# A change to a kernel

A Trainium2 kernel in Tile. Each change is traced through the code before it is run; then its result is given, and at the end why.

## The inputs

From the reference program:

~~~python
D_MODEL = 1024
BATCH = 1
SEQ = 2048
DEPTH = 1
CHUNK = 64
N_MIXERS = 3
PLE_DIM = 256
D_FF = 4 * D_MODEL
NORM_EPS = 1e-6
SSM_GROUP = 16
SSM_GROUPS = D_MODEL // SSM_GROUP
SSM_STATE = 64
DT_MIN = 1e-3
DT_MAX = 1e-1
CONV_WIDTH = 3
FOX_HEAD_DIM = 64
FOX_HEADS = D_MODEL // FOX_HEAD_DIM
Q_BLOCK = 128
N_SSM_LAYERS = len(range(0, DEPTH, N_MIXERS))
N_CONV_LAYERS = len(range(1, DEPTH, N_MIXERS))
N_FOX_LAYERS = len(range(2, DEPTH, N_MIXERS))
kernel_name = "interleaved_s5_shortconv_fox_trunk"
_drawn_inputs = setup_inputs
def setup_inputs(seed: int = 0) -> dict:
    key = jax.random.key(seed)
    ks = jax.random.split(key, 26)
    f32 = jnp.float32
    nrm = lambda k, shape, s: jax.random.normal(k, shape, f32) * s
    gain = lambda k, shape: 1.0 + 0.05 * jax.random.normal(k, shape, f32)
    ns, nc, nf = N_SSM_LAYERS, N_CONV_LAYERS, N_FOX_LAYERS
    G, P, H = SSM_GROUPS, SSM_STATE, SSM_GROUP
    lam_im_init = jnp.broadcast_to(jnp.arange(P, dtype=f32) * math.pi, (ns, G, P))
    return {
        "x": nrm(ks[0], (BATCH, SEQ, D_MODEL), 1.0),
        "p": nrm(ks[1], (DEPTH, BATCH, SEQ, PLE_DIM), 1.0),
        "norm_mix": gain(ks[2], (DEPTH, D_MODEL)),
        "norm_ffn": gain(ks[3], (DEPTH, D_MODEL)),
        "norm_ple": gain(ks[4], (DEPTH, D_MODEL)),
        "norm_final": gain(ks[5], (D_MODEL,)),
        "ssm_lam_re": -0.5 + 0.01 * jax.random.normal(ks[6], (ns, G, P), f32),
        "ssm_lam_im": lam_im_init + 0.01 * jax.random.normal(ks[7], (ns, G, P), f32),
        "ssm_log_dt": jax.random.uniform(ks[8], (ns, G), f32, math.log(DT_MIN), math.log(DT_MAX)),
        "ssm_b_re": nrm(ks[9], (ns, G, P, H), (2 * H) ** -0.5),
        "ssm_b_im": nrm(ks[10], (ns, G, P, H), (2 * H) ** -0.5),
        "ssm_c_re": nrm(ks[11], (ns, G, H, P), (2 * P) ** -0.5),
        "ssm_c_im": nrm(ks[12], (ns, G, H, P), (2 * P) ** -0.5),
        "ssm_d": nrm(ks[13], (ns, D_MODEL), 1.0),
        "ssm_w_glu": nrm(ks[14], (ns, D_MODEL, 2 * D_MODEL), D_MODEL ** -0.5),
        "conv_w_in": nrm(ks[15], (nc, D_MODEL, 3 * D_MODEL), D_MODEL ** -0.5),
        "conv_w": nrm(ks[16], (nc, CONV_WIDTH, D_MODEL), CONV_WIDTH ** -0.5),
        "conv_w_out": nrm(ks[17], (nc, D_MODEL, D_MODEL), D_MODEL ** -0.5),
        "fox_w_in": nrm(ks[18], (nf, D_MODEL, 3 * D_MODEL + FOX_HEADS), D_MODEL ** -0.5),
        "fox_b_f": 3.0 + 0.5 * jax.random.normal(ks[19], (nf, FOX_HEADS), f32),
        "fox_w_out": nrm(ks[20], (nf, D_MODEL, D_MODEL), D_MODEL ** -0.5),
        "mlp_w1": nrm(ks[21], (DEPTH, D_MODEL, D_FF), D_MODEL ** -0.5),
        "mlp_w2": nrm(ks[22], (DEPTH, D_FF, D_MODEL), D_FF ** -0.5),
        "ple_w": nrm(ks[23], (DEPTH, PLE_DIM, D_MODEL), PLE_DIM ** -0.5),
        "ple_gate_w": nrm(ks[24], (DEPTH, D_MODEL, D_MODEL), D_MODEL ** -0.5),
    }
def setup_inputs(seed=0):
    import zlib
    import numpy as np
    out = dict(_drawn_inputs(seed))
    spreads = {}
    factors = {'norm_mix': 2.73,
     'norm_ple': 26.102,
     'ssm_lam_re': 64.0,
     'ssm_log_dt': 2.669,
     'ssm_b_re': 10.042,
     'ssm_b_im': 9.838,
     'ssm_c_re': 3.74,
     'ssm_c_im': 10.011}
    for name, (base, spread) in spreads.items():
        noise = np.random.default_rng([zlib.crc32(name.encode()), seed]).standard_normal(out[name].shape)
        drawn = base * np.exp(spread * noise) if base else spread * noise
        out[name] = __import__('jax').numpy.asarray(drawn.astype(out[name].dtype))
    for name, factor in factors.items():
        out[name] = (out[name] * factor).astype(out[name].dtype)
    return out
~~~

## The kernel

This version passes the check below. Parts that the changes do not touch are left out, as marked.

~~~python
import math
from contextlib import ExitStack
import concourse.bass as bass
import concourse.tile as tile
from concourse import mybir
from concourse.masks import make_identity
from concourse._compat import with_exitstack
F32 = mybir.dt.float32
F32R = mybir.dt.float32r
I32 = mybir.dt.int32
AF = mybir.ActivationFunctionType
ALU = mybir.AluOpType
PSUM = bass.MemoryType.PSUM
DRAM = bass.MemoryType.DRAM
P = 128
L = 2048
D = 1024
G = 64
H = 16
S = 64
T = 8
C = 128
HALF = T * C
KT = D // P
DFF = 4 * D
PLE = 256
EPS = 1e-6
NOCT = 8
MAGIC = 12582912.0
SHARED = ("xl", "xn", "ym")
MANUAL = {mybir.EngineType.PE, mybir.EngineType.DVE, mybir.EngineType.Pool, mybir.EngineType.Activation}
# ... lines 32 to 55 left out
):
    nc = tc.nc
    pe, dve, act, pool, sp = nc.tensor, nc.vector, nc.scalar, nc.gpsimd, nc.sync
    xv = x[0].rearrange("(b c t) d -> b c t d", b=2, t=T)
    ov = out[0].rearrange("(b c t) d -> b c t d", b=2, t=T)
    pv = p[0, 0].rearrange("(b c t) d -> b c t d", b=2, t=T)
    def tt(o, a, b, op):
        return dve.tensor_tensor(out=o, in0=a, in1=b, op=op)
    def mul(o, a, b):
        return tt(o, a, b, ALU.mult)
    def add(o, a, b):
        return tt(o, a, b, ALU.add)
    def sub(o, a, b):
        return tt(o, a, b, ALU.subtract)
    def ts(o, a, s1, op0, s2=None, op1=None):
        if s2 is None:
            return dve.tensor_scalar(out=o, in0=a, scalar1=s1, scalar2=None, op0=op0)
        return dve.tensor_scalar(out=o, in0=a, scalar1=s1, scalar2=s2, op0=op0, op1=op1)
    def stt(o, a, s, b, op0, op1):
        return dve.scalar_tensor_tensor(out=o, in0=a, scalar=s, in1=b, op0=op0, op1=op1)
    def f32(ap):
        return ap.bitcast(F32)
    const = ctx.enter_context(tc.tile_pool(name="const", bufs=1))
    small = ctx.enter_context(tc.tile_pool(name="small", bufs=2))
    actp = ctx.enter_context(tc.tile_pool(name="actp", bufs=32))
    ps_tp = ctx.enter_context(tc.tile_pool(name="ps_tp", bufs=2, space=PSUM))
    ps_s5 = ctx.enter_context(tc.tile_pool(name="ps_s5", bufs=2, space=PSUM))
    sums0 = ExitStack()
    ps_x = sums0.enter_context(tc.tile_pool(name="ps_x", bufs=2, space=PSUM))
    ps_mm = None
    wp = ctx.enter_context(tc.tile_pool(name="wp", bufs=11, side="right"))
    dram = ctx.enter_context(tc.tile_pool(name="dram", bufs=1, space=DRAM))
    w_d = dram.tile([NOCT, P, 8 * P], F32, name="w_d")
    v_d = dram.tile([NOCT, P, 8 * P], F32, name="v_d")
    k_d = dram.tile([G, H, 15 * H], F32, name="k_d")
    y_d = dram.tile([KT, P, T, C], F32, name="y_d")
    pp_d = dram.tile([2, T, P, D], F32, name="pp_d")
    ident = const.tile([P, P], F32, name="ident")
    make_identity(nc, ident)
    al = const.tile([P, 8, NOCT, 2, 2, 4], F32, name="al")
    carry = const.tile([P, 2, 32], F32, name="carry")
    dve.memset(carry, 0.0)
    g_ffn = const.tile([P, KT], F32, name="g_ffn")
    g_ple = const.tile([P, KT], F32, name="g_ple")
    def rstd_steps(ss, n, name, res):
        v = small.tile([P, T], F32, tag="rs_v", name=f"v_{name}")[:, :n]
        ts(v, ss, 1.0 / D, ALU.mult, EPS, ALU.add)
        yield
        h = small.tile([P, T], I32, tag="rs_h", name=f"h_{name}")[:, :n]
        ts(h, v.bitcast(I32), 1, ALU.logical_shift_right)
        yield
        hf = small.tile([P, T], F32, tag="rs_f", name=f"hf_{name}")[:, :n]
        dve.tensor_copy(out=hf, in_=h)
        yield
        yi = small.tile([P, T], I32, tag="rs_i", name=f"yi_{name}")[:, :n]
# ... lines 111 to 113 left out
        for k in range(3):
            q = small.tile([P, T], F32, tag="rs_q", name=f"q{k}_{name}")[:, :n]
# ... lines 116 to 119 left out
            y2 = small.tile([P, T], F32, tag=f"rs_y{k}", name=f"y{k}_{name}", bufs=4 if k == 2 else 2)[:, :n]
# ... lines 121 to 125 left out
    def rstd_of(ss, n, name):
        res = []
        for _ in rstd_steps(ss, n, name, res):
            pass
        return res[0]
    def stat_loads(hb):
        tiles = []
        for t in range(T):
            for k in range(2):
                tl = actp.tile([P, 512], F32, tag="act", name=f"xld_{hb}_{t}_{k}")
                sp.dma_start(out=tl, in_=xv[hb, :, t, k * 512:(k + 1) * 512])
                tiles.append((t, k, tl))
        return tiles
    def stat_squares(hb, tiles, ss=None):
        if ss is None:
            ss = small.tile([P, 2, T], F32, tag="ss", name=f"ss_{hb}", bufs=1)
        for t, k, tl in tiles:
            act.activation(tl, tl, AF.Square, accum_out=ss[:, k, t:t + 1])
        return ss
    def stat_steps(hb, ss, res):
        s1 = small.tile([P, T], F32, tag="s1", name=f"s1_{hb}")
        add(s1, ss[:, 0], ss[:, 1])
        yield
        yield from rstd_steps(s1[:, :], T, f"x{hb}", res)
    s5 = ExitStack()
    par = s5.enter_context(tc.tile_pool(name="par", bufs=1, side="right"))
    tmp = ExitStack()
    pr0 = tmp.enter_context(tc.tile_pool(name="pr0", bufs=1, side="right"))
    ldt = pr0.tile([P, G], F32, name="ldt")
    sp.dma_start(out=ldt, in_=log_dt[0].partition_broadcast(P))
    lamn = pr0.tile([G, 2, 2, S], F32, name="lamn")
    for d in range(2):
        sp.dma_start(out=lamn[:, 0, d], in_=lam_re[0])
        sp.dma_start(out=lamn[:, 1, d], in_=lam_im[0])
    bn = [pr0.tile([G, S, H], F32, name=f"bn{i}") for i in range(2)]
    cn = [pr0.tile([G, H, S], F32, name=f"cn{i}") for i in range(2)]
    gmix = pr0.tile([G, H], F32, name="gmix")
    sp.dma_start(out=gmix, in_=norm_mix[0].rearrange("(g h) -> g h", h=H))
    for i, b in enumerate((b_re, b_im)):
        sp.dma_start(out=bn[i], in_=b[0])
        pool.tensor_tensor(out=bn[i], in0=bn[i], in1=gmix[:].unsqueeze(1).broadcast_to([G, S, H]), op=ALU.mult)
    for i, c in enumerate((c_re, c_im)):
        sp.dma_start(out=cn[i], in_=c[0])
    dn = pr0.tile([H, 2, 4, 32], F32, name="dn")
    pool.memset(dn, 0.0)
    sp.dma_start(out=dn[:, 0, :, 0:H], in_=d_skip[0].rearrange("(j q h) -> j q h", q=4, h=H))
    sp.dma_start(out=dn[:, 1, :, 0:H], in_=norm_mix[0].rearrange("(j q h) -> j q h", q=4, h=H))
    gn = pr0.tile([KT, 2, P], F32, name="gn")
    sp.dma_start(out=gn[:, 0], in_=norm_ffn[0].rearrange("(k q) -> k q", q=P))
    sp.dma_start(out=gn[:, 1], in_=norm_ple[0].rearrange("(k q) -> k q", q=P))
    xs0 = stat_loads(0)
    sgn = pr0.tile([P, 1], F32, name="sgn")
    pool.memset(sgn[0:S], 1.0)
    pool.memset(sgn[S:P], -1.0)
    zpad = pr0.tile([P, KT, 7 * H], F32, name="zpad")
# ... lines 181 to 183 left out
    def ptile(name, shape=(P, G), dt=F32):
        return pr0.tile(list(shape), dt, name=name)
    startup = ExitStack()
    startup.enter_context(tc.manual_schedule(engines={mybir.EngineType.Activation}))
    tpl = ps_tp.tile([P, 2, G], F32, tag="tp", name="tp_lam")
# ... lines 189 to 194 left out
    z1 = par.tile([P, G + 1, H], F32, name="z1")
    z2 = par.tile([P, G, H], F32, name="z2")
    y1 = par.tile([P, G, H], F32, name="y1")
    y2 = par.tile([P, G, H], F32, name="y2")
    def turned(above, below, hh, nm, pool_=None, tag="s5"):
        if pool_ is None:
            ps = ps_x.tile([P, 2, 8, G], F32, tag="x", name=f"bc_{nm}_{hh}")[:, 0]
        else:
            ps = pool_.tile([P, 8, G], F32, tag=tag, name=f"bc_{nm}_{hh}")
        for h in range(8):
            for half, src in enumerate((above, below)):
                if half:
                    pe.matmul(ps[S:P, h], src(hh * 8 + h), ident[0:G, 0:G], start=True, stop=True)
                else:
                    pe.transpose(out=ps[0:S, h], in_=src(hh * 8 + h), identity=ident[0:G, 0:G])
        return ps[:, :].rearrange("p h g -> p g h")
# ... lines 211 to 286 left out
    pw_r = par.tile([P, 9, G], F32, name="pw_r")
    pw_i = par.tile([P, 9, G], F32, name="pw_i")
# ... lines 289 to 319 left out
    zt = pr0.tile([P, G, H], F32, name="zt")
# ... lines 321 to 328 left out
    tps = ps_tp.tile([P, 64], F32, tag="tp", name="tp_small")
# ... lines 330 to 343 left out
    dg = par.tile([P, H, H], F32, name="dg")
# ... lines 345 to 349 left out
    for lo, n in ((1, 1), (2, 2), (4, 4)):
        q1 = pr0.tile([P, 4, G], F32, tag="q1", name=f"q1_{lo}", bufs=2)[:, :n]
        q2 = pr0.tile([P, 4, G], F32, tag="q2", name=f"q2_{lo}", bufs=2)[:, :n]
        q3 = pr0.tile([P, 4, G], F32, tag="q3", name=f"q3_{lo}", bufs=2)[:, :n]
        q4 = pr0.tile([P, 4, G], F32, tag="q4", name=f"q4_{lo}", bufs=2)[:, :n]
# ... lines 355 to 363 left out
    sq = small.tile([P, 2, NOCT, 4], F32, name="sq", bufs=1)
# ... lines 365 to 371 left out
    def decay_steps():
        for k in range(7):
            re, im = al[:, k, :, 0, 0], al[:, k, :, 1, 0]
            mul(sq[:, 0], re, re)
            yield
            mul(sq[:, 1], im, im)
            yield
            ri = al[:, k + 1, :, 1, 1]
            mul(ri, re, im)
            yield
            tt(al[:, k + 1, :, 0], sq[:, 0].unsqueeze(2).broadcast_to([P, NOCT, 2, 4]),
               sq[:, 1].unsqueeze(2).broadcast_to([P, NOCT, 2, 4]), ALU.subtract)
            yield
            for r_ in range(2):
                ts(al[:, k + 1, :, 1, r_], ri, 2.0 - 4 * r_, ALU.mult)
                yield
    startup.close()
    tmp.close()
    beside = []
    def tick(n=None):
        for _ in range(n or TICK):
            if beside:
                g = beside.pop(0)
                if next(g, StopIteration) is not StopIteration:
                    beside.append(g)
    W_DVE, V_DVE = (0, 1), (0, 2, 4, 6)
    TICK = 4
    class Octet:
        def __init__(self, o, hb, sb, nb, rstd, sink):
            self.o, self.hb, self.sb, self.nb, self.rstd, self.sink = o, hb, sb, nb, rstd, sink
            self.g0, self.nm = 8 * o, f"{hb}_{o}"
        def tile(self, name, shape, tag=None):
            tag = tag or name
            if self.hb == 0 and tag in SHARED:
                return wp.tile(list(shape), F32, tag="w", name=f"{name}_{self.nm}")
            return self.sb.tile(list(shape), F32, tag=tag, name=f"{name}_{self.nm}", bufs=self.nb.get(tag, 1))
        def load(self):
            self.xl = self.tile("xl", (P, T, P))
            sp.dma_start(out=self.xl, in_=xv[self.hb, :, :, self.o * P:(self.o + 1) * P])
        def norm(self, by_dve=False):
            o, xl = self.o, self.xl
            self.xn = self.tile("xn", (P, 8, T, H))
            for t in range(T):
                o_, i_, r_ = self.xn[:, :, t], xl[:, t].rearrange("p (g h) -> p g h", h=H), self.rstd[0][:, t:t + 1]
                if by_dve:
                    ts(o_, i_, r_, ALU.mult)
                else:
                    act.activation(o_, i_, AF.Copy, scale=r_)
            if self.hb:
                self.wm = self.tile("wm", (P, 8, P))
                sp.dma_start(out=self.wm[:].rearrange("p g m -> p (g m)"), in_=w_d[o])
        def turn(self):
            self.u = self.tile("u", (P, 8, C))
            for k in range(2):
                ps = ps_tp.tile([P, 4, C], F32, tag="tp", name=f"tpu_{self.nm}_{k}")
                for j in range(4):
                    pe.transpose(out=ps[:, j], in_=self.xn[:, 4 * k + j].rearrange("p t h -> p (t h)"),
                                 identity=ident)
                act.copy(self.u[:, 4 * k:4 * k + 4], ps)
        def powers(self, pw, sl):
            return pw[:, sl, self.g0:self.g0 + 8].rearrange("p k g -> p g k").unsqueeze(3).broadcast_to([P, 8, 8, H])
        def spread(self, z):
            return z[:, self.g0:self.g0 + 8].unsqueeze(2).broadcast_to([P, 8, 8, H])
        def outer(self, name, sl, za, zb, on_pool):
            eng = pool if on_pool else dve
            a_ = self.tile(name, (P, 8, 8, H))
            n = 4 if on_pool else 8
            for j in range(0, 8, n):
                js = slice(j, j + n)
                b_ = self.tile(f"{name}b{j}", (P, n, 8, H), tag="pa" if on_pool else "tm")
# ... lines 442 to 448 left out
            return a_
        def make_w(self):
            self.gm = self.outer("gm", slice(7, None, -1), z1, z2, self.o not in W_DVE)
        def turn_w(self):
            self.wm = self.gm[:].rearrange("p g s h -> p g (s h)")
            for k in range(2):
                ps = ps_tp.tile([P, 4, P], F32, tag="tp", name=f"tpw_{self.nm}_{k}")
                for j in range(4):
                    pe.transpose(out=ps[:, j], in_=self.gm[:, 4 * k + j].rearrange("p s h -> p (s h)"), identity=ident)
                act.copy(self.wm[:, 4 * k:4 * k + 4], ps)
            sp.dma_start(out=w_d[self.o], in_=self.wm.rearrange("p g m -> p (g m)"))
        def make_v(self):
            o, g0 = self.o, self.g0
            if self.hb:
                self.vm = self.tile("vm", (P, 8, 8, H))
                sp.dma_start(out=self.vm[:].rearrange("p g k h -> p (g k h)"), in_=v_d[o])
            else:
                self.vm = self.outer("vm", slice(1, 9), y1, y2, o not in V_DVE)
                sp.dma_start(out=v_d[o], in_=self.vm[:].rearrange("p g k h -> p (g k h)"))
        def make_k(self):
            kp = ps_s5.tile([P, 2, P], F32, tag="s5", name=f"kp_{self.nm}")
# ... lines 470 to 479 left out
            if self.o % 2 == 0:
                self.kt = self.sb.tile([P, 4, P], F32, tag="kt", name=f"kt_{self.nm}", bufs=1)
# ... lines 482 to 485 left out
        def place_k(self):
            o, g0 = self.o, self.g0
            if self.hb == 0:
# ... lines 489 to 494 left out
                mm = self.sb.tile([P, 16, P], F32, tag="mm", name=f"mm_{self.nm}", bufs=1)
                a.mm, self.mm = mm[:, 0:8], mm[:, 8:16]
            else:
                n = 8
                mm = self.mm = self.tile("mm", (P, 8, P))
# ... lines 500 to 503 left out
        def sums(self):
            if self.hb == 0:
                self.xs = ps_x.tile([P, 2, 4, C], F32, tag="x", name=f"xs_{self.nm}")
# ... lines 507 to 512 left out
            self.xs = self.tile("xs", (P, 2, 4, C))
            for e in range(2):
                ps = ps_s5.tile([P, 4, C], F32, tag="s5", name=f"s{e}_{self.nm}")
# ... lines 516 to 519 left out
        def scan(self):
            xs, o, i0 = self.xs, self.o, 4 * self.o
            tm = self.tile("tm", (P, 16 * (C // 2)))
            def amul(k, src, n):
                t_ = tm[:, :16 * n].rearrange("p (a n) -> p a n", n=n)
                a_ = al[:, k, o].rearrange("p a r i -> p (a r i)").unsqueeze(2).broadcast_to([P, 16, n])
                s_ = src.rearrange("p r i c -> p (r i) c").unsqueeze(1).broadcast_to([P, 2, 8, n])
                mul(t_, a_, s_)
                t4 = tm[:, :16 * n].rearrange("p (a r i n) -> p a r i n", a=2, r=2, i=4)
                return t4[:, 0], t4[:, 1, ::-1]
            for k in range(6 if self.hb else 7):
                l = 1 << k
                t1, t2 = amul(k, xs[:, :, :, l - 1::2 * l], C // (2 * l))
                yield
                dst = xs[:, :, :, 2 * l - 1::2 * l]
                add(dst, dst, t1)
                yield
                add(dst, dst, t2)
                yield
            cr = carry[:, :, i0:i0 + 4].unsqueeze(3)
            if self.hb == 0:
                for k in range(5, -1, -1):
                    l = 1 << k
                    t1, t2 = amul(k, xs[:, :, :, 2 * l - 1:C - 1:2 * l], C // (2 * l) - 1)
                    yield
                    dst = xs[:, :, :, 3 * l - 1::2 * l]
                    add(dst, dst, t1)
                    yield
                    add(dst, dst, t2)
                    yield
                return
            self.es = es = self.tile("es", (P, 2, 4, C))
            e0 = es[:, :, :, 0:1]
            pool.tensor_copy(out=e0, in_=cr)
            for k in range(6, -1, -1):
                l = 1 << k
                t1, t2 = amul(k, es[:, :, :, 0::2 * l], C // (2 * l))
                yield
                dst = es[:, :, :, l::2 * l]
                add(dst, t1, xs[:, :, :, l - 1::2 * l])
                yield
                add(dst, dst, t2)
                yield
        def stack(self):
            xs = self.xs
            if self.hb:
                dd = xs[:].rearrange("p r i c -> p (r i c)").rearrange("p (i e c) -> p i e c", i=4, e=2)
                for e in range(2):
                    for c in range(2):
                        act.copy(dd[c * S:(c + 1) * S, :, e], self.es[e * S:(e + 1) * S, c])
                self.dd = [dd[:, i, e] for i in range(4) for e in range(2)]
                return
            dd = [self.tile(f"dd{e}", (P, 4, C)) for e in range(2)]
            copy = (lambda o_, i_: dve.tensor_copy(out=o_, in_=i_)) if self.o % 2 else act.copy
            for e in range(2):
                (dve if self.o % 2 else pool).memset(dd[e][:, :, 0:1], 0.0)
                for c in range(2):
                    copy(dd[e][c * S:(c + 1) * S, :, 1:], xs[e * S:(e + 1) * S, c, :, 0:C - 1])
            copy(carry[:, :, 4 * self.o:4 * self.o + 4].unsqueeze(3), xs[:, :, :, C - 1:C])
            self.dd = [dd[e][:, i] for i in range(4) for e in range(2)]
        def outs(self):
            self.ym = self.tile("ym", (P, T, P), tag="xn" if self.hb else "ym")
            for k in range(2):
                ps = ps_s5.tile([P, 4, T, H], F32, tag="s5", name=f"y_{self.nm}_{k}")
                for j in range(4):
                    gl = 4 * k + j
                    o_ = ps[:, j].rearrange("p t h -> p (t h)")
                    pe.matmul(out=o_, lhsT=self.dd[gl], rhs=self.vm[:, gl].rearrange("p k h -> p (k h)"),
                              start=True, stop=False)
                    pe.matmul(out=o_, lhsT=self.u[:, gl], rhs=self.mm[:, gl], start=False, stop=True)
                act.activation(self.ym[:, :, 64 * k:64 * k + 64].rearrange("p t (g h) -> p g t h", h=H), ps,
                               AF.Gelu_apprx_tanh)
        def back(self):
            for k in range(2):
                ps = ps_tp.tile([P, 4, C], F32, tag="tp", name=f"tpy_{self.nm}_{k}")
                for j in range(4):
                    pe.transpose(out=ps[:, j], in_=self.ym[:, 4 * k + j], identity=ident)
                self.sink(self.o, k, ps[:].rearrange("p t c -> p (t c)"))
        def outs_turned(self):
            ym = self.tile("ym", (P, 8, C), tag="xn")
            for k in range(2):
                ps = ps_mm.tile([P, 4, C], F32, tag="mm", name=f"y_{self.nm}_{k}")
                for j in range(4):
                    gl = 4 * k + j
                    pe.matmul(out=ps[:, j], lhsT=self.vm[:, gl].rearrange("p k h -> p (k h)"), rhs=self.dd[gl],
                              start=True, stop=False)
                    pe.matmul(out=ps[:, j], lhsT=self.mm[:, gl], rhs=self.u[:, gl], start=False, stop=True)
                act.activation(ym[:, 4 * k:4 * k + 4], ps, AF.Gelu_apprx_tanh)
            yv = y_d[self.o].rearrange("(g h) t c -> t h g c", h=H)
            for t in range(T):
                pool.dma_start(out=yv[t], in_=ym[t * H:(t + 1) * H])
    def together(gens, *at):
        gens, n, at = list(gens), 0, list(at)
        while gens:
            gens = [g for g in gens if next(g, StopIteration) is not StopIteration]
            n += 1
            while at and at[0][0] <= n:
                at.pop(0)[1]()
    ah, al_ = {}, {}
    def new_act(kt, th, nm):
        ah[kt, th] = actp.tile([P, 512], F32R, tag="act", name=f"ah_{nm}_{kt}_{th}")
        al_[kt, th] = actp.tile([P, 512], F32R, tag="act", name=f"al_{nm}_{kt}_{th}")
        return ah[kt, th], al_[kt, th]
    def split(h_, l_, src):
        act.copy(h_, src)
        sub(l_, src, f32(h_))
    lows = []
    def sink0(kt, th, ps):
        h_, l_ = new_act(kt, th, "y0")
        act.copy(h_, ps)
        lows.append(lambda: sub(l_[:], ps, f32(h_[:])))
    def low(n):
        for _ in range(min(n, len(lows))):
            lows.pop(0)()
    class Ple:
        wh, wl, raw = {}, {}, {}
        def __init__(self, hb, th):
            self.hb, self.th, self.nm = hb, th, f"{hb}_{th}"
            self.last = (hb, th) == (1, 1)
        @classmethod
        def load_weights(cls):
            for k in range(2):
                for dh in range(2):
                    cls.raw[k, dh] = actp.tile([P, 512], F32, tag="act", name=f"plw_{k}_{dh}")
                    sp.dma_start(out=cls.raw[k, dh], in_=ple_w[0, k * P:(k + 1) * P, dh * 512:(dh + 1) * 512])
        @classmethod
        def weights(cls):
            for i, raw in cls.raw.items():
                cls.wh[i] = actp.tile([P, 512], F32R, tag="act", name="plwh_%d_%d" % i)
                cls.wl[i] = actp.tile([P, 512], F32R, tag="act", name="plwl_%d_%d" % i)
                act.copy(cls.wh[i], raw)
        @classmethod
        def weights_rest(cls):
            for i, raw in cls.raw.items():
                pool.tensor_tensor(out=cls.wl[i], in0=raw, in1=f32(cls.wh[i][:]), op=ALU.subtract)
        def tiles(self, name, dt=F32):
            if self.last:
                t = wp.tile([P, 2, 512], dt, tag="w", name=f"{name}_{self.nm}")
                return [t[:, k] for k in range(2)]
            return [actp.tile([P, 512], dt, tag="act", name=f"{name}_{self.nm}_{k}")[:] for k in range(2)]
        def load(self):
            self.pl = [t.rearrange("p (a b) -> p a b", a=2) for t in self.tiles("pl")]
            for j in range(2):
                sp.dma_start(out=self.pl[j], in_=pv[self.hb, :, 4 * self.th + 2 * j:4 * self.th + 2 * j + 2])
        def turn(self, early=False):
            self.h = self.tiles("ph", F32R)
            self.ps = []
            for k in range(2):
                ps = (ps_s5 if early else ps_tp).tile([P, 4, C], F32, tag="s5" if early else "tp", name=f"tpp_{self.nm}_{k}")
                for t in range(4):
                    pe.transpose(out=ps[:, t], in_=self.pl[t // 2][:, t % 2, k * P:(k + 1) * P], identity=ident)
                pf = ps[:].rearrange("p t c -> p (t c)")
                act.copy(self.h[k], pf)
                self.ps.append(pf)
        def rest(self):
            self.lo = self.tiles("plo", F32R)
            for k in range(2):
                sub(self.lo[k], self.ps[k], f32(self.h[k]))
        def product(self, t, dh):
            wh, wl = self.wh, self.wl
            cs_ = slice(t * C, t * C + C)
            if dh == 0:
                self.po = wp.tile([P, 2, 512], F32, tag="w", name=f"po_{self.nm}_{t}")
            ps = ps_s5.tile([P, 512], F32, tag="s5", name=f"pp_{self.nm}_{t}_{dh}")
            for k in range(2):
                pe.matmul(out=ps, lhsT=self.h[k][:, cs_], rhs=wh[k, dh], start=k == 0, stop=False)
                pe.matmul(out=ps, lhsT=self.h[k][:, cs_], rhs=wl[k, dh], start=False, stop=False)
                pe.matmul(out=ps, lhsT=self.lo[k][:, cs_], rhs=wh[k, dh], start=False, stop=k == 1)
            act.copy(self.po[:, dh], ps)
            if dh:
                pool.dma_start(out=pp_d[self.hb, 4 * self.th + t], in_=self.po[:].rearrange("p a b -> p (a b)"))
    wv = w_glu[0].rearrange("(k q) (s m) -> k q s m", q=P, s=2)
    EARLY = 5
    early = {}
    def early_load():
        for k in range(0, EARLY, 2):
            raw = wp.tile([P, 2, 512], F32, tag="w", name=f"raw_e{k}")
            for i in range(min(2, EARLY - k)):
                sp.dma_start(out=raw[:, i].rearrange("p (a b) -> p a b", a=2), in_=wv[k + i, :, :, 0:256])
                early["raw", k + i] = raw[:, i]
    def early_high():
        for k in range(EARLY):
            w_ = wp.tile([P, 2, 512], F32R, tag="w", name=f"w_glu_0_0_{k}")
            act.copy(w_[:, 0], early["raw", k])
            early["w", k] = w_[:, 0], w_[:, 1]
    def early_low():
        for k in range(EARLY):
            h_, l_ = early["w", k]
            sub(l_, early["raw", k], f32(h_))
            yield
    def early_product(t, which):
        if ("ps", t) not in early:
            early["ps", t] = ps_mm.tile([P, 2, 256], F32, tag="mm", name=f"glu_0_0_{t}")
        pf = early["ps", t][:].rearrange("p s m -> p (s m)")
        cs_ = slice(t * C, t * C + C)
        for k in range(EARLY):
            wh, wl = early["w", k]
            for i in which:
                lhs = al_[k, 0] if i == 2 else ah[k, 0]
                pe.matmul(out=pf, lhsT=lhs[:, cs_], rhs=wl if i == 1 else wh, start=k == 0 and i == 0, stop=False)
    sp0 = s5.enter_context(tc.tile_pool(name="s5p", bufs=1, side="right"))
    nb0 = dict(u=4, vm=4, dd0=2, dd1=2, gm=3, tm=2)
    NP = NOCT // 2
    PLAN0 = [
        (1, [("make_k", 0), ("make_k", 1), ("norm", 2), ("turn_w", 2), ("some", 2), ("fill", 1), ("norm", 3),
             ("make_v", 3), ("make_w", 4), ("lpl", 2)]),
        (9, [("rest", 1), ("place_k", 1), ("turn_w", 3), ("some", 2),
              ("turn", 2), ("some", 1), ("turn", 3), ("load", 4), ("load", 5), ("some", 3)]),
    ]
    PLAN1 = [
        (1, [("outs", -2), ("outs", -1), ("norm", 2), ("make_k", 0), ("make_k", 1), ("turn_w", 2),
             ("some", 1), ("turn", 2), ("norm", 3), ("some", 1), ("turn_w", 3), ("some", 1), ("turn", 3), ("some", 1),
             ("fill", None), ("some", 2), ("make_v", 3), ("make_w", 4)]),
        (24, [("place_k", 1), ("lpl", 3), ("load", 4), ("load", 5)]),
        (33, [("rest", None), ("back", -2), ("some", 2)]),
        (38, [("low", 1)]), (39, [("low", 1), ("back", -1)]),
    ]
    PLAN2 = [
        (1, [("outs", -2), ("outs", -1), ("make_k", 0), ("make_k", 1), ("some", 2), ("square", 2), ("back", -2), ("some", 2), ("square", 2)]),
        (24, [("place_k", 1)]),
        (27, [("low", 1)]), (28, [("low", 1), ("some", 1), ("back", -1), ("some", 2), ("square", 2)]),
        (38, [("low", 1)]), (39, [("low", 1), ("some", 8), ("square", 2)]),
    ]
    PLE_TURN = {0: (0, 1), 1: (2,), 2: (3,)}
    ples = [Ple(j // 2, j % 2) for j in range(4)]
    with tc.manual_schedule(engines=MANUAL):
        rs0, rs1, s1 = [], [], []
        octs = [Octet(o, 0, sp0, nb0, rs0, sink0) for o in range(NOCT)]
        pairs = [octs[2 * k:2 * k + 2] for k in range(NP)]
        def each(k, *names):
            if 0 <= k < NP:
                for name in names:
                    for q in pairs[k]:
                        getattr(q, name)()
        todo = []
        def some(n):
            for _ in range(min(n, len(todo))):
                q, t, dh = todo.pop(0)
                q.product(t, dh)
        def do(what, i=None):
            if what == "some":
                some(i)
            elif what == "square":
                square(i)
            elif what == "low":
                low(i)
            elif what == "lpl":
                if i < len(ples) and not hasattr(ples[i], "pl"):
                    ples[i].load()
            elif what == "fill":
                ples[i].turn()
            elif what == "rest":
                ples[i].rest()
                todo.extend((ples[i], t, dh) for t in range(4) for dh in range(2))
            else:
                getattr(octs[i], what)()
        each(0, "load")
        beside.append(decay_steps())
        a, b = pairs[0]
        octs[2].make_w()
        octs[1].make_v()
        a.make_w()
        a.turn_w()
        Ple.load_weights()
        for j in PLE_TURN[0]:
            ples[j].load()
        beside.insert(0, stat_steps(0, ss0, rs0))
        while len(beside) > 1:
            tick(1)
        b.norm(True)
        a.norm()
        ples[0].turn(True)
        a.turn()
        a.sums()
        b.make_w()
        b.turn_w()
        b.turn()
        b.sums()
        while beside:
            tick(1)
        a.make_v()
        do("rest", 0)
        each(1, "load")
        Ple.weights()
        Ple.weights_rest()
        octs[3].make_w()
        def late_squares():
            s1.append(small.tile([P, T], F32, tag="s1", name="s1_1"))
            for t in range(T):
                tl = wp.tile([P, D], F32, tag="w", name=f"xld_1_{t}")
                pool.dma_start(out=tl, in_=xv[1, :, t])
                act.activation(tl, tl, AF.Square, accum_out=s1[0][:, t:t + 1])
                yield
        squares = late_squares()
        def square(n=1):
            for _ in range(n):
                next(squares, None)
        for k in range(NP):
            a, b = 2 * k, 2 * k + 1
            if k == 0:
                plan0 = PLAN0
            elif k < NP - 1:
                plan0 = PLAN1
            else:
                plan0 = PLAN2
            at = [(n, lambda w=w, i=i: do(w, a + i if w not in ("some", "square", "low", "lpl", "fill", "rest") else
                                          k + 1 if i is None else i))
                  for n, acts in plan0 for w, i in acts
                  if not (w in ("load", "make_w", "make_v") and a + i >= NOCT)]
            if k == NP - 1:
                at += [(25, early_load), (36, early_high)]
            together((q.scan() for q in pairs[k]), *sorted(at, key=lambda t: t[0]))
            octs[a].stack()
            if k < NP - 1:
                octs[a + 2].sums()
            octs[b].stack()
            if k < NP - 1:
                octs[a + 2].make_v()
                low(2)
                octs[a + 3].sums()
                if a + 5 < NOCT:
                    octs[a + 5].make_w()
        a, b = pairs[-1]
        sums0.close()
        ps_mm = ctx.enter_context(tc.tile_pool(name="ps_mm", bufs=4, space=PSUM))
        early_product(0, (0, 2))
        a.outs()
        b.outs()
        early_product(1, (0, 2))
        together([rstd_steps(s1[0][:, :], T, "x1", rs1), early_low()])
        a.back()
        low(2)
        early_product(2, (0, 2))
        b.back()
        low(2)
        early_product(3, (0, 2))
        for t in range(4):
            early_product(t, (1,))
    s5.close()
    xp = ctx.enter_context(tc.tile_pool(name="xp", bufs=8, reuse_waits="tile"))
    rawp = ctx.enter_context(tc.tile_pool(name="rawp", bufs=5, side="right", reuse_waits="tile"))
    xt = {}
    def load_x(hb):
        for t in range(T):
            xt[hb, t] = xp.tile([P, D], F32, tag="x", name=f"x{hb}_{t}")
            sp.dma_start(out=xt[hb, t], in_=xv[hb, :, t])
    tmps, aps = [], []
    def tmp_tile(nm, n=512):
        pool_, width = tmps[-1]
        return pool_.tile([P, width], F32, tag="t", name=nm, bufs=3)[:, :n]
    def weight(srcs, nm, parts=None):
        raw = rawp.tile([P, 512], F32, tag="raw", name=f"raw_{nm}")
        w = 512 // len(srcs)
        for i, src in enumerate(srcs):
            sp.dma_start(out=raw[:, i * w:(i + 1) * w] if len(src.shape) == 2
                         else raw[:].rearrange("p (a b) -> p a b", a=src.shape[1]), in_=src)
        if parts is None:
            w_ = wp.tile([P, 2, 512], F32R, tag="w", name=f"w_{nm}")
            parts = w_[:, 0], w_[:, 1]
        split(*parts, raw)
        return parts
    def mm3(ps, lh, ll, rh, rl, first, last):
        pe.matmul(out=ps, lhsT=lh, rhs=rh, start=first, stop=False)
        pe.matmul(out=ps, lhsT=lh, rhs=rl, start=False, stop=False)
        pe.matmul(out=ps, lhsT=ll, rhs=rh, start=False, stop=last)
    def half_rstd(hb, th, nm):
        ss = small.tile([P, 2, 4], F32, tag="ss2", name=f"ss_{nm}")
        for t in range(4):
            for k in range(2):
                junk = tmp_tile(f"jk_{nm}_{t}_{k}")
                act.activation(junk, xt[hb, 4 * th + t][:, k * 512:(k + 1) * 512], AF.Square,
                               accum_out=ss[:, k, t:t + 1])
        s1 = small.tile([P, 4], F32, tag="ss1", name=f"s1_{nm}")
        add(s1, ss[:, 0], ss[:, 1])
        return rstd_of(s1[:, :], 4, nm)
    def transposed(hb, th, gain, nm, ks=range(KT)):
        for k in ks:
            ps = ps_tp.tile([P, 4, C], F32, tag="tp", name=f"tpx_{nm}_{k}_{th}")
            for t in range(4):
                pe.transpose(out=ps[:, t], in_=xt[hb, 4 * th + t][:, k * P:(k + 1) * P], identity=ident)
            h_, l_ = new_act(k, th, nm)
            pf = ps[:].rearrange("p t c -> p (t c)")
            act.activation(h_, pf, AF.Copy, scale=gain[:, k:k + 1])
            stt(l_, pf, gain[:, k:k + 1], f32(h_[:]), ALU.mult, ALU.subtract)
    AHEAD = {4: (0, 1), 5: (2, 3), 6: (4, 5), 7: (6, 7)}
    FIRST = 1
    def glu(hb, between, mid=lambda: None):
        def piece(blk, k):
            parts = None
            if hb and blk == 0 and k >= 3:
                parts = [aps[0].tile([P, 512], F32R, tag="at", name=f"w{c}_glu_{k}")[:] for c in range(2)]
            return weight([wv[k, :, :, blk * 256:blk * 256 + 256]], f"glu_{hb}_{blk}_{k}", parts)
        def finish_step(blk, t, ps):
            sg_ = tmp_tile(f"sg_{hb}_{blk}_{t}", 256)
            act.activation(sg_, ps[:, 1], AF.Tanh, scale=0.5)
            m_ = tmp_tile(f"gm_{hb}_{blk}_{t}", 256)
            stt(m_, sg_, 1.0, ps[:, 0], ALU.add, ALU.mult)
            xd = xt[hb, t][:, blk * 256:blk * 256 + 256]
            stt(xd, m_, 0.5, xd, ALU.mult, ALU.add)
# ... lines 919 to 923 left out
        def products(blk, t, upto):
            ps, done = begun.pop((blk, t), (None, 0))
            if ps is None:
                ps = ps_mm.tile([P, 2, 256], F32, tag="mm", name=f"glu_{hb}_{blk}_{t}")
            pf = ps[:].rearrange("p s m -> p (s m)")
            cs_ = slice((t % 4) * C, (t % 4) * C + C)
            for k in range(done, upto):
                mm3(pf, ah[k, t // 4][:, cs_], al_[k, t // 4][:, cs_], wt[k][0], wt[k][1], k == 0, k == KT - 1)
            begun[blk, t] = ps, upto
            return ps
# ... lines 934 to 945 left out
                def one():
                    if ks:
                        nxt.append(piece(blk + 1, ks.pop(0)))
# ... lines 949 to 955 left out
    def mlp(hb, ap_):
        transposed(hb, 1, g_ffn, f"f{hb}")
        rs2 = []
        NG = DFF // 256
        def scales():
            for th in range(2):
                r = half_rstd(hb, th, f"f{hb}_{th}")
                r2 = small.tile([P, 4], F32, tag="r2", name=f"r2_{hb}_{th}", bufs=4)
                mul(r2, r, r)
                rs2.append(r2)
        def up(g):
# ... lines 967 to 969 left out
            for th in range(2):
                for f in range(2):
                    ps = ps_mm.tile([P, 512], F32, tag="mm", name=f"up_{hb}_{g}_{f}_{th}")
# ... lines 973 to 976 left out
                    r = ap_.tile([P, 512], F32, tag="ra", name=f"r_{hb}_{g}_{f}_{th}", bufs=4)
                    act.activation(r, ps, AF.Relu)
                    a_ = ap_.tile([P, 512], F32, tag="ra", name=f"a_{hb}_{g}_{f}_{th}", bufs=4)
                    stt(a_, ps, 0.0, r, ALU.max, ALU.mult)
                    h_ = ap_.tile([P, 512], F32R, tag="at", name=f"ath_{hb}_{g}_{f}_{th}")
                    l_ = ap_.tile([P, 512], F32R, tag="at", name=f"atl_{hb}_{g}_{f}_{th}")
# ... lines 983 to 985 left out
        def down(g, at):
            wt = {(f, dh): weight([w2[0, g * 256 + f * P:g * 256 + (f + 1) * P, dh * 512:(dh + 1) * 512]],
                                  f"w2_{hb}_{g}_{f}_{dh}") for dh in range(2) for f in range(2)}
            for t in range(T):
                cs_ = slice((t % 4) * C, (t % 4) * C + C)
                for dh in range(2):
                    ps = ps_mm.tile([P, 512], F32, tag="mm", name=f"dn_{hb}_{g}_{t}_{dh}")
# ... lines 993 to 1005 left out
    def gate(hb, ap_):
        rs3 = []
        for th in range(2):
# ... lines 1009 to 1011 left out
            r2 = small.tile([P, 4], F32, tag="r2", name=f"r3_{hb}_{th}", bufs=4)
            ts(r2, r, 0.5, ALU.mult)
            rs3.append(r2)
        ss = small.tile([P, 3, T], F32, tag="ss3", name=f"ss_o{hb}")
        for dh in range(2):
            wt = [weight([gate_w[0, k * P:(k + 1) * P, dh * 512:(dh + 1) * 512]], f"gw_{hb}_{dh}_{k}")
                  for k in range(KT)]
            for t in range(T):
                cs_ = slice((t % 4) * C, (t % 4) * C + C)
                pp = ap_.tile([P, 512], F32, tag="at", name=f"ppl_{hb}_{dh}_{t}")
                sp.dma_start(out=pp, in_=pp_d[hb, t, :, dh * 512:(dh + 1) * 512])
                n = 2 if dh == 1 and t == T - 1 else 1
                for i in range(n):
                    sl = slice(i * 512 // n, (i + 1) * 512 // n)
                    ps = ps_mm.tile([P, 512 // n], F32, tag="mm", name=f"gt_{hb}_{dh}_{t}_{i}")
# ... lines 1027 to 1040 left out
    LAST = {1: 0, 3: 2, 5: 4, 7: 6}
    def finish(hb, t0, t1, ss):
        n = t1 - t0
        s1 = small.tile([P, 4], F32, tag="s13", name=f"s1_o{hb}_{t0}")[:, :n]
# ... lines 1045 to 1058 left out
    sp1 = sb1.enter_context(tc.tile_pool(name="s5q", bufs=1, reuse_waits="tile"))
# ... lines 1060 to 1063 left out
    EVERY = 4
    def scan_part(o, n, one):
        if not hasattr(o1[o], "gen"):
            o1[o].gen = o1[o].scan()
        for i in range(n):
            if next(o1[o].gen, StopIteration) is StopIteration:
                break
            if i % EVERY == EVERY - 1:
                one()
    for o in range(NOCT):
        b_ = 3 + 10 * o // 3
        for at_, ph_, what in ((b_ - 2, 1, "load"), (b_ - 1, 1, "norm"), (b_, 0, "turn"), (b_ + 1, 0, "sums"), (b_ + 1, 1, "make_v"),
                               (b_ + 1, 1, "place_k"), (b_ + 1, 1, 13), (b_ + 2, 1, 13), (b_ + 3, 1, 99),
                               (b_ + 3, 1, "stack"), (b_ + 5, 0, "outs_turned")):
            plan.setdefault((at_, ph_), []).append((o, what))
    step = [0]
    def mixer1(ph_, one=lambda: None):
        for o, what in sorted(plan.get((step[0], ph_), []), key=lambda a: a[1] != "norm"):
            if isinstance(what, int):
                scan_part(o, what, one)
            else:
                getattr(o1[o], what)()
        step[0] += ph_
# ... lines 1087 to 1091 left out
    tmps[-1] = ctx.enter_context(tc.tile_pool(name="tp_", bufs=3, reuse_waits="tile")), 512
    ap_ = ctx.enter_context(tc.tile_pool(name="ap_", bufs=16, reuse_waits="tile"))
    aps.append(ap_)
    g_fin = ap_.tile([P, D], F32, name="g_fin", bufs=1)
    sp.dma_start(out=g_fin, in_=norm_final.partition_broadcast(P))
    mlp(0, ap_)
    gate(0, ap_)
    def load_y(th):
        for k in range(KT):
            raw = rawp.tile([P, 512], F32, tag="raw", name=f"raw_y_{k}_{th}")
            sp.dma_start(out=raw[:].rearrange("p (t c) -> p t c", c=C), in_=y_d[k][:, 4 * th:4 * th + 4])
            h_, l_ = new_act(k, th, "y1")
            split(h_[:], l_[:], raw)
    load_y(0)
    def rest_of_half():
        load_y(1)
        load_x(1)
# ... lines 1109 to 1111 left out
_INS = ['x', 'p', 'norm_mix', 'norm_ffn', 'norm_ple', 'norm_final', 'ssm_lam_re', 'ssm_lam_im',
        'ssm_log_dt', 'ssm_b_re', 'ssm_b_im', 'ssm_c_re', 'ssm_c_im', 'ssm_d', 'ssm_w_glu',
        'mlp_w1', 'mlp_w2', 'ple_w', 'ple_gate_w']
_OUTS = [((1, 2048, 1024), 'float32')]
def kernel(**inputs):
# ... lines 1117 to 1123 left out
    for name in _INS:
        a = _np.ascontiguousarray(inputs[name])
        arrays[f"in_{name}_dram"] = a
        args.append(nc.dram_tensor(f"in_{name}_dram", a.shape, _mybir.dt.from_np(a.dtype), kind="ExternalInput").ap())
    for i, (shape, dtype) in enumerate(_OUTS):
        dt = _mybir.dt.from_np(_np.dtype(dtype))
        args.append(nc.dram_tensor(f"out_{i}_dram", shape, dt, kind="ExternalOutput").ap())
# ... lines 1131 to 1135 left out
~~~

## The check

Each version is built for the chip and then run in the instruction-level simulator with its race detector on. The run must end, and the outputs must be finite and agree with the reference within bounds. A version can fail by a data race, a semaphore race, a deadlock, NaN or inf, wrong values, a read of memory that it has not written, or a refusal by the build. The simulator fills memory that was never written with NaN and refuses most reads of bytes that still belong to an earlier tile. Tile gives a tile its slot at its first write; tiles of one tag take their slots in the order in which the code first writes them, while other ready work may be reordered; a deadlock over slots is found when the kernel is built. The race detector takes semaphore waits and drains, with what follows from them, as order. Queue order serves between TensorE's matmuls and transposes, except in the row-tile case below; on another engine it does not order a compute instruction's write after an earlier compute instruction's read, whatever the distance. It also counts as data races, when nothing orders them, two engines on one PSUM bank and 32-partition quadrant, reads included; two matmuls from different row tiles of one tiling mode into one bank and quadrant; and two Pool instructions in which different Q7 cores both read or both write the same 16 partitions, the cores being counted from each operand's start partition. A wait on an engine's compute instruction covers its earlier compute instructions. Most reads of SBUF or PSUM bytes last written under another tensor's name are refused, padding included.

## Change 1, to the kernel above

~~~diff
--- before.py
+++ after.py
@@ -589,9 +589,9 @@
                     pe.matmul(out=o_, lhsT=self.u[:, gl], rhs=self.mm[:, gl], start=False, stop=True)
                 act.activation(self.ym[:, :, 64 * k:64 * k + 64].rearrange("p t (g h) -> p g t h", h=H), ps,
                                AF.Gelu_apprx_tanh)
-        def back(self):
+        def back(self, s5_=False):
             for k in range(2):
-                ps = ps_tp.tile([P, 4, C], F32, tag="tp", name=f"tpy_{self.nm}_{k}")
+                ps = (ps_s5 if s5_ else ps_tp).tile([P, 4, C], F32, tag="s5" if s5_ else "tp", name=f"tpy_{self.nm}_{k}")
                 for j in range(4):
                     pe.transpose(out=ps[:, j], in_=self.ym[:, 4 * k + j], identity=ident)
                 self.sink(self.o, k, ps[:].rearrange("p t c -> p (t c)"))
@@ -721,24 +721,24 @@
     nb0 = dict(u=4, vm=4, dd0=2, dd1=2, gm=3, tm=2)
     NP = NOCT // 2
     PLAN0 = [
-        (1, [("make_k", 0), ("make_k", 1), ("norm", 2), ("turn_w", 2), ("some", 2), ("fill", 1), ("norm", 3),
-             ("make_v", 3), ("make_w", 4), ("lpl", 2)]),
-        (9, [("rest", 1), ("place_k", 1), ("turn_w", 3), ("some", 2),
-              ("turn", 2), ("some", 1), ("turn", 3), ("load", 4), ("load", 5), ("some", 3)]),
+        (1, [("make_k", 0), ("make_k", 1), ("norm", 2), ("turn_w", 2), ("some", 1), ("turn", 2), ("some", 1), ("fill", 1), ("norm", 3),
+             ("some", 2), ("make_v", 3), ("make_w", 4), ("lpl", 2)]),
+        (10, [("place_k", 1), ("load", 4), ("load", 5), ("sql", 2)]),
+        (16, [("rest", 1), ("turn_w", 3), ("some", 1), ("turn", 3), ("some", 3)]),
     ]
     PLAN1 = [
-        (1, [("outs", -2), ("outs", -1), ("norm", 2), ("make_k", 0), ("make_k", 1), ("turn_w", 2),
+        (1, [("rest", -1), ("outs", -2), ("outs", -1), ("norm", 2), ("make_k", 0), ("make_k", 1), ("turn_w", 2),
              ("some", 1), ("turn", 2), ("norm", 3), ("some", 1), ("turn_w", 3), ("some", 1), ("turn", 3), ("some", 1),
-             ("fill", None), ("some", 2), ("make_v", 3), ("make_w", 4)]),
-        (24, [("place_k", 1), ("lpl", 3), ("load", 4), ("load", 5)]),
-        (33, [("rest", None), ("back", -2), ("some", 2)]),
-        (38, [("low", 1)]), (39, [("low", 1), ("back", -1)]),
+             ("back", -2), ("square", 8), ("some", 2), ("make_v", 3), ("make_w", 4)]),
+        (24, [("place_k", 1), ("lpl", 3), ("load", 4), ("load", 5), ("sql", 3)]),
+        (38, [("low", 1)]), (39, [("low", 1), ("fill", -1), ("some", 2), ("back2", -1)]),
     ]
     PLAN2 = [
-        (1, [("outs", -2), ("outs", -1), ("make_k", 0), ("make_k", 1), ("some", 2), ("square", 2), ("back", -2), ("some", 2), ("square", 2)]),
+        (1, [("rest", -1), ("outs", -2), ("outs", -1), ("make_k", 0), ("make_k", 1), ("some", 2), ("back", -2), ("square", 8),
+             ("some", 2), ("back2", -1), ("some", 4)]),
         (24, [("place_k", 1)]),
-        (27, [("low", 1)]), (28, [("low", 1), ("some", 1), ("back", -1), ("some", 2), ("square", 2)]),
-        (38, [("low", 1)]), (39, [("low", 1), ("some", 8), ("square", 2)]),
+        (28, [("low", 1), ("glu", 1)]), (29, [("low", 1)]),
+        (38, [("low", 1)]), (39, [("low", 1), ("glu", 0)]),
     ]
     PLE_TURN = {0: (0, 1), 1: (2,), 2: (3,)}
     ples = [Ple(j // 2, j % 2) for j in range(4)]
@@ -763,6 +763,12 @@
                 square(i)
             elif what == "low":
                 low(i)
+            elif what == "sql":
+                square_load(i)
+            elif what == "back2":
+                octs[i].back(True)
+            elif what == "glu":
+                early_load() if i else early_high()
             elif what == "lpl":
                 if i < len(ples) and not hasattr(ples[i], "pl"):
                     ples[i].load()
@@ -774,15 +780,17 @@
             else:
                 getattr(octs[i], what)()
         each(0, "load")
+        Ple.load_weights()
+        for j in PLE_TURN[0]:
+            ples[j].load()
+        Ple.weights()
         beside.append(decay_steps())
         a, b = pairs[0]
         octs[2].make_w()
+        Ple.weights_rest()
         octs[1].make_v()
         a.make_w()
         a.turn_w()
-        Ple.load_weights()
-        for j in PLE_TURN[0]:
-            ples[j].load()
         beside.insert(0, stat_steps(0, ss0, rs0))
         while len(beside) > 1:
             tick(1)
@@ -800,20 +808,19 @@
         a.make_v()
         do("rest", 0)
         each(1, "load")
-        Ple.weights()
-        Ple.weights_rest()
         octs[3].make_w()
-        def late_squares():
-            s1.append(small.tile([P, T], F32, tag="s1", name="s1_1"))
-            for t in range(T):
-                tl = wp.tile([P, D], F32, tag="w", name=f"xld_1_{t}")
-                pool.dma_start(out=tl, in_=xv[1, :, t])
-                act.activation(tl, tl, AF.Square, accum_out=s1[0][:, t:t + 1])
-                yield
-        squares = late_squares()
-        def square(n=1):
-            for _ in range(n):
-                next(squares, None)
+        s1.append(small.tile([P, T], F32, tag="s1", name="s1_1"))
+        xq = []
+        def square_load(n):
+            for t in range(len(xq), len(xq) + n):
+                xq.append(wp.tile([P, D], F32, tag="w", name=f"xld_1_{t}"))
+                sp.dma_start(out=xq[t], in_=xv[1, :, t])
+                squares.append(t)
+        squares = []
+        def square(n):
+            for _ in range(min(n, len(squares))):
+                t = squares.pop(0)
+                act.activation(xq[t], xq[t], AF.Square, accum_out=s1[0][:, t:t + 1])
         for k in range(NP):
             a, b = 2 * k, 2 * k + 1
             if k == 0:
@@ -822,12 +829,10 @@
                 plan0 = PLAN1
             else:
                 plan0 = PLAN2
-            at = [(n, lambda w=w, i=i: do(w, a + i if w not in ("some", "square", "low", "lpl", "fill", "rest") else
-                                          k + 1 if i is None else i))
+            at = [(n, lambda w=w, i=i: do(w, a + i if w not in ("some", "square", "low", "lpl", "fill", "rest", "sql", "glu") else
+                                          k + (w == "fill") if i == -1 else i))
                   for n, acts in plan0 for w, i in acts
-                  if not (w in ("load", "make_w", "make_v") and a + i >= NOCT)]
-            if k == NP - 1:
-                at += [(25, early_load), (36, early_high)]
+                  if not (w in ("load", "make_w", "make_v") and a + i >= NOCT or w == "rest" and i == -1 and k < 2)]
             together((q.scan() for q in pairs[k]), *sorted(at, key=lambda t: t[0]))
             octs[a].stack()
             if k < NP - 1:
~~~

### Trace

1. The diff, in order.
 - `back(self, s5_=False)`: the two `tpy` tiles can now come from `ps_s5` (tag "s5", 2 slots).
 - PLAN0, PLAN1, PLAN2: `turn 2` goes to round 1. `rest 1`, `turn_w 3` and `turn 3` go to round 16. `fill` goes to round 39 with its `rest` in the next trip. `back2` is added, squares are split into load and use, and the glu steps are listed.
 - `do`: adds `sql`, `back2`, `glu`.
 - Start: `Ple.load_weights`, two `load`s, `weights` and `weights_rest` move forward (actp, tag "act", 32 slots).
 - `late_squares` becomes `square_load` on `sp` plus `square` on `act` (wp, tag "w", 11 slots).
 - `at`: a new index rule for -1, a filter for `rest`, and no separate early_load/early_high.

2. Index rule. `k + (w == "fill") if i == -1 else i`: at k=1 `fill` gives 2, at k=2 it gives 3. `rest -1` is dropped at k=1 by `k < 2`, and gives 2 at k=2 and 3 at k=3. `fill 1` and `rest 1` in PLAN0 stay 1. Ples 0 to 3 each get turn, then rest, once. `back2` is absent from the tuple, so it takes a-1: octets 1, 3, 5. `back -2` takes 0, 2, 4, and 6 and 7 remain after the loop. Each octet is turned back once.

3. Do the rounds exist? `scan` with hb=0 yields 7*3 + 6*3 = 39 times, so round 39 is reached and every listed action runs.

4. Product counts. Each `rest` adds 8.
 - k=0: 1+1+2, then 1+3 = 8, all of ple 0.
 - k=1: 1+1+1+1+2, then 2 = 8, ple 1.
 - k=2: the same 8, ple 2.
 - k=3: 2+2+4 = 8, ple 3.
 No half-filled `po` is left over.

5. Do startup tiles overfill actp? There are 16 `xld_0` tiles, 4 raw, 4 `pl`, 4 `wh` and 4 `wl`: 32, exactly the slots. `ph` of ple 0, two tiles, then needs two back. The Square on `tl` is the last visible use of the xld tiles, and `ss0` is used as finished. Pool reads `raw` in `weights_rest` after ACT wrote `wh`, an edge Tile makes. Both operands are in SBUF, legal for Pool.

6. actp at the tight point, k=3. Octets 0 to 3 hold 16 and the weights hold 8. Ple 2's `ph` and `plo` end with its last product at k=2 round 39. Ple 3 uses wp because `self.last` holds. `back 4` and `back2` 5 add 4 high tiles at once, and the lows add 4 at rounds 28, 29, 38, 39: 16+8+4+4 = 32. No slot from an unfinished product is needed. At k=2 the count is 16+8+4 = 28. Octets 6 and 7 need 8 more, which the weights give after the last product.

7. ps_tp (2 slots). In k=0, `turn 2` precedes `fill 1`. The ple 1 tiles stay until `rest 1` in round 16, which precedes `turn_w 3`. Between them stand `norm`, `some` (ps_s5), makes and loads. The body of `place_k` is partly left out and is not guessed at. In k=1, `back -2` holds both slots until the lows at 38 and 39. `fill` follows those lows, and `rest` opens the next trip before any `turn_w`. In k=3, `rest 3` precedes `back 4`.

8. ps_s5 with `back2`. In k=1 and k=2 the two products of round 39 precede it. Afterwards `stack` and `sums` (hb=0, `ps_x`) follow, then `low(2)` empties both slots before `outs` and `make_k`. `low(2)` stands under `k < NP - 1`, true at k=1 and k=2.

9. k=3 is different: `("back2", -1), ("some", 4)` in round 1. The lows list holds [4.0, 4.1, 5.0, 5.1]. Both s5 slots stay with octet 5 until rounds 38 and 39, yet the next product wants one now. Is that a cycle? PE stops at the product matmul, ACT at its copy into `po`, Pool at the pp_d DMA. DVE must reach round 38 alone. Its work is `scan`, whose `xs` was computed in the previous trip and whose `tm` is its own, plus the subs at 28 and 29. Those read ps_tp tiles and highs that ACT wrote before the stalled copy. Their `l_` slots are free by step 6. So DVE goes on, the subs at 38 and 39 free the two banks, and PE resumes: a long stall and no cycle on the printed lines. `place_k` at round 24 could close one if a DVE operation in it waited on PE, ACT or Pool work behind the stall; those lines are left out.

10. Then wp. The raw_e tiles come after po t2 and t3 in tag order and so wait too, but DVE needs nothing from them before round 39. `early_high` follows on ACT after the product copies. Live then: 3 raw, 5 w_glu, `ph` and `plo` until the products end, 10 in all, with `po` going out by DMA. `ym` of 6 and 7 make 8+2 = 10 once ple 3 is done, below 11.

11. wp earlier. k=0 after round 10: xn3, xl4, xl5, xld0, xld1 and `po`s. k=1 start: xl4, xl5, xld0, xld1, ym0, ym1, xn4 = 7 plus at most 4 `po`, 11. The DMAs of those `po`s were all queued on Pool in k=0 ahead of `octs[a + 5].make_w()`, so they do not wait for it. k=1 after round 24: xl6, xl7, xld2 to 4, pl3, ym1 = 7 plus late `po`s. k=3 round 1: ph3, plo3, xld5 to 7, ym4, ym5 = 7 plus at most 4.

12. Squares. `square_load` takes 2, 3, 3 = 8 tiles. `square 8` uses 2, 3, 3 in k=1, 2, 3. All columns of `s1[0]` are written before `rstd_steps(s1[0]...)`. Tag "s1" has 2 slots for two tiles. The range is fixed before the appends. Each square waits on its sp DMA, and the tile is released after it.

13. Do lows meet their readers? `early_product(0, (0, 2))` reads `al_[k, 0]` for k below 5, written by the lows of k=1 to k=3. The four lows of k=3 are used up, so each `low(2)` after `a.back()` and `b.back()` fits its own pair.

14. Banks and operands. `[P,4,C]` fp32 is 2 KiB, one bank, the same size as before under tag "s5". PE, ACT and DVE touch each tile through tracked dependencies in sequence. The Trainium skill's PSUM page requires two engines to be kept apart by bank and quadrant, and the tile edges and releases do that here. Octet 5's transposes each write whole columns with start semantics, with no accumulation left open.

15. `u` (4), `mm` (1), `gm` (3): `turn 4` follows `outs 0`; `place_k` follows `outs` of the previous pair at 24 against 1; `turn_w 3` at 16 still precedes sums of octet 3. The order of gm makers on Pool relative to `make_k` is unchanged; `weights_rest` merely sits between makers.

16. Weighing. No fault found. The riskiest new access is the product after `back2` in k=3, which needs a bank held by two delayed subs. It closes because `scan` and the `low` steps on DVE need nothing from PE, ACT or Pool past that point. The leftover risk is an unseen `place_k` line or the builder's slot search. The forecast is that the version passes.

Verdict before the run: it passes the check (chance of passing: 80 in 100).

### Result

The version passed the check.

## Why change 1 passed

A near version read memory that it had not written, or went out of bounds:

~~~text
RuntimeError: Attempt to read data for sbuf tensor s1_1_809 (id: 166) accessed memory that's partially uninitialized
~~~

From that version to this one:

~~~diff
--- before.py
+++ after.py
@@ -730,10 +730,10 @@
         (1, [("rest", -1), ("outs", -2), ("outs", -1), ("norm", 2), ("make_k", 0), ("make_k", 1), ("turn_w", 2),
              ("some", 1), ("turn", 2), ("norm", 3), ("some", 1), ("turn_w", 3), ("some", 1), ("turn", 3), ("some", 1),
-             ("back", -2), ("square", 2), ("some", 2), ("make_v", 3), ("make_w", 4)]),
-        (24, [("place_k", 1), ("lpl", 3), ("load", 4), ("load", 5), ("sql", 2)]),
+             ("back", -2), ("square", 8), ("some", 2), ("make_v", 3), ("make_w", 4)]),
+        (24, [("place_k", 1), ("lpl", 3), ("load", 4), ("load", 5), ("sql", 3)]),
         (38, [("low", 1)]), (39, [("low", 1), ("fill", -1), ("some", 2), ("back2", -1)]),
     ]
     PLAN2 = [
-        (1, [("rest", -1), ("outs", -2), ("outs", -1), ("make_k", 0), ("make_k", 1), ("some", 2), ("back", -2), ("square", 2),
+        (1, [("rest", -1), ("outs", -2), ("outs", -1), ("make_k", 0), ("make_k", 1), ("some", 2), ("back", -2), ("square", 8),
              ("some", 2), ("back2", -1), ("some", 4)]),
         (24, [("place_k", 1)]),
@@ -819,5 +819,5 @@
         squares = []
         def square(n):
-            for _ in range(n):
+            for _ in range(min(n, len(squares))):
                 t = squares.pop(0)
                 act.activation(xq[t], xq[t], AF.Square, accum_out=s1[0][:, t:t + 1])
~~~

The place that could most easily have broken is `s1[0]`. Its eight columns are filled one at a time by `accum_out=s1[0][:, t:t + 1]` and read whole by `rstd_steps(s1[0][:, :], T, "x1", rs1)`.

`PLAN1` runs at k=1 and k=2. In the near version `("sql", 2)` ran once from `PLAN0` and twice from `PLAN1`, giving 6 loads. `("square", 2)` ran at k=1, 2, 3, giving 6 squares. Columns 6 and 7 were never written, hence "accessed memory that's partially uninitialized" on `s1_1_809`.

Here the loads are 2 + 3 + 3 = 8. `("square", 8)` drains whatever is loaded: 2, 3 and 3. The bound `range(min(n, len(squares)))` lets the 8 exceed the queue. Without it `squares.pop(0)` would meet an empty list at k=1 (not run).

The counts come from the code. The rule that a read needs written bytes comes from the check, and the message shows it applied.

On a chip. No chip run of this version is shown, and a pass in the simulator leaves that open.

The trace in hindsight. Step 12 decided it: "2, 3, 3 = 8 tiles", used 2, 3, 3, so every column is written. It does not name the `min` bound that makes `("square", 8)` legal. 

Step 16 ranked the long stall on the `ps_s5` banks as the riskiest access instead. The pass settles for the build and simulator that steps 9 to 11 hide no slot deadlock. Steps 7 and 9 left `place_k` open because its lines are partly left out. Step 14's "start semantics" for the transposes is not read off the printed call, which carries no flags.

To carry over. When per-column accumulations are split into separately scheduled loads and uses, add up both counts over every trip of each plan against the width read later, and check that a use count larger than the queue is bounded.
